# Retention score operands: the high and low parts of the rotated q and k, and the paired view over them, placed in one SBUF allocation

A Trainium2 kernel in raw Bass, reviewed for correctness before it was run.

## The reference

~~~python
import math
import jax
import jax.numpy as jnp
from jax import lax
import numpy as np
import jax, jax.numpy as jnp
D_MODEL = 2048
BATCH = 1
SEQ = 256
DEPTH = 1
D_MIX = D_MODEL
D_POOL = D_MIX // 2
POOL_WINDOWS = (2, 4, 8, 16)
N_POOL_GROUPS = len(POOL_WINDOWS)
POOL_GROUP = D_POOL // N_POOL_GROUPS
D_ATTN = D_MIX - D_POOL
HEAD_DIM = 128
N_HEADS = D_ATTN // HEAD_DIM
IDX_HEADS = 16
IDX_DIM = 64
TOPK_MAX = 256
Q_BLOCK = 128
D_FF = 5632
CONV_WIDTH = 3
EPS = 1e-6
D_IN = D_POOL + 3 * D_ATTN + IDX_HEADS * IDX_DIM + IDX_DIM + IDX_HEADS
def rmsnorm(x, g):
    xf = x.astype(jnp.float32)
    y = xf * lax.rsqrt(jnp.mean(xf * xf, axis=-1, keepdims=True) + EPS)
    return (y * g.astype(jnp.float32)).astype(x.dtype)
def pool_mixer(u, pool_w, pool_scale):
    B, S, C = u.shape
    uf = u.astype(jnp.float32)
    csum = jnp.concatenate([jnp.zeros((B, 1, C), jnp.float32), jnp.cumsum(uf, axis=1)], axis=1)
    t = jnp.arange(S)
    outs = []
    for gi, w in enumerate(POOL_WINDOWS):
        lo = jnp.maximum(t + 1 - w, 0)
        cnt = (t + 1 - lo).astype(jnp.float32)[None, :, None]
        c_g = csum[:, :, gi * POOL_GROUP:(gi + 1) * POOL_GROUP]
        mean = (c_g[:, 1:] - c_g[:, lo]) / cnt
        outs.append(mean - uf[:, :, gi * POOL_GROUP:(gi + 1) * POOL_GROUP])
    d = jnp.stack(outs, axis=2).astype(u.dtype)
    y = jnp.einsum('bsgc,gcd->bsgd', d, pool_w).reshape(B, S, C)
    return y * pool_scale
def dsa_attention(q, k, v, q_idx, k_idx, w_idx):
    B, S, H, Dh = q.shape
    topk = min(TOPK_MAX, S // 4)
    n_blocks = S // Q_BLOCK
    key_pos = jnp.arange(S)
    scale = Dh ** -0.5
    neg = jnp.finfo(jnp.float32).min
    def one_block(blk):
        start = blk * Q_BLOCK
        qb = lax.dynamic_slice_in_dim(q, start, Q_BLOCK, axis=1)
        qib = lax.dynamic_slice_in_dim(q_idx, start, Q_BLOCK, axis=1)
        wb = lax.dynamic_slice_in_dim(w_idx, start, Q_BLOCK, axis=1)
        q_pos = start + jnp.arange(Q_BLOCK)
        rel = jax.nn.relu(jnp.einsum('bthd,bsd->bths', qib.astype(jnp.float32), k_idx.astype(jnp.float32)))
        iscore = jnp.einsum('bths,bth->bts', rel, wb.astype(jnp.float32))
        causal = key_pos[None, :] <= q_pos[:, None]
        iscore = jnp.where(causal[None], iscore, neg)
        _, sel = lax.top_k(iscore, topk)
        valid = sel <= q_pos[None, :, None]
        k_sel = jax.vmap(lambda kb, ib: kb[ib])(k, sel)
        v_sel = jax.vmap(lambda vb, ib: vb[ib])(v, sel)
        s = jnp.einsum('bthd,btjhd->bhtj', qb, k_sel).astype(jnp.float32) * scale
        s = jnp.where(valid[:, None], s, neg)
        p = jax.nn.softmax(s, axis=-1).astype(v.dtype)
        return jnp.einsum('bhtj,btjhd->bthd', p, v_sel)
    out = lax.map(one_block, jnp.arange(n_blocks, dtype=jnp.int32))
    return jnp.transpose(out, (1, 0, 2, 3, 4)).reshape(B, S, H * Dh)
def conv_ffn(h, w_up, conv_w, conv_b, w_down):
    B, S, _ = h.shape
    up = h @ w_up
    up_p = jnp.pad(up, ((0, 0), (CONV_WIDTH - 1, 0), (0, 0)))
    c = conv_b + sum(conv_w[j] * up_p[:, j:j + S] for j in range(CONV_WIDTH))
    gate, val = jnp.split(c, 2, axis=-1)
    return (jax.nn.silu(gate) * val) @ w_down
def first_inputs(seed: int = 0) -> dict:
    key = jax.random.key(seed)
    ks = jax.random.split(key, 14)
    f32 = jnp.float32
    nrm = lambda k, shape, s: jax.random.normal(k, shape, f32) * s
    return {
        "x": nrm(ks[0], (BATCH, SEQ, D_MODEL), 1.0),
        "attn_norm_g": 1.0 + nrm(ks[1], (D_MODEL,), 0.02),
        "w_in": nrm(ks[2], (D_MODEL, D_IN), D_MODEL ** -0.5),
        "pool_w": nrm(ks[3], (N_POOL_GROUPS, POOL_GROUP, POOL_GROUP), POOL_GROUP ** -0.5),
        "pool_scale": 1.0 + nrm(ks[4], (D_POOL,), 0.02),
        "q_norm_g": 1.0 + nrm(ks[5], (HEAD_DIM,), 0.02),
        "k_norm_g": 1.0 + nrm(ks[6], (HEAD_DIM,), 0.02),
        "w_out": nrm(ks[7], (D_MIX, D_MODEL), D_MIX ** -0.5),
        "ffn_norm_g": 1.0 + nrm(ks[8], (D_MODEL,), 0.02),
        "w_up": nrm(ks[9], (D_MODEL, 2 * D_FF), D_MODEL ** -0.5),
        "conv_w": nrm(ks[10], (CONV_WIDTH, 2 * D_FF), CONV_WIDTH ** -0.5),
        "conv_b": nrm(ks[11], (2 * D_FF,), 0.01),
        "w_down": nrm(ks[12], (D_FF, D_MODEL), D_FF ** -0.5),
    }
def first_block(x, attn_norm_g, w_in, pool_w, pool_scale, q_norm_g, k_norm_g, w_out,
              ffn_norm_g, w_up, conv_w, conv_b, w_down):
    B, S, _ = x.shape
    for _layer in range(DEPTH):
        h = rmsnorm(x, attn_norm_g)
        z = h @ w_in
        o = 0
        u_pool = z[..., o:o + D_POOL]; o += D_POOL
        q = z[..., o:o + D_ATTN].reshape(B, S, N_HEADS, HEAD_DIM); o += D_ATTN
        k = z[..., o:o + D_ATTN].reshape(B, S, N_HEADS, HEAD_DIM); o += D_ATTN
        v = z[..., o:o + D_ATTN].reshape(B, S, N_HEADS, HEAD_DIM); o += D_ATTN
        q_idx = z[..., o:o + IDX_HEADS * IDX_DIM].reshape(B, S, IDX_HEADS, IDX_DIM); o += IDX_HEADS * IDX_DIM
        k_idx = z[..., o:o + IDX_DIM]; o += IDX_DIM
        w_idx = z[..., o:o + IDX_HEADS] * (IDX_HEADS ** -0.5) * (IDX_DIM ** -0.5)
        q = rmsnorm(q, q_norm_g)
        k = rmsnorm(k, k_norm_g)
        y_pool = pool_mixer(u_pool, pool_w, pool_scale)
        y_attn = dsa_attention(q, k, v, q_idx, k_idx, w_idx)
        x = x + jnp.concatenate([y_pool, y_attn], axis=-1) @ w_out
        x = x + conv_ffn(rmsnorm(x, ffn_norm_g), w_up, conv_w, conv_b, w_down)
    return x
DEPTH_2 = 2
N_MIXERS = 2
N_FOX_LAYERS = (DEPTH_2 + 1) // 2
N_RET_LAYERS = DEPTH_2 // 2
FOX_HEAD_DIM = 128
FOX_HEADS = D_MODEL // FOX_HEAD_DIM
FOX_WIDTH = FOX_HEADS * FOX_HEAD_DIM
FOX_BLOCK = 128
FOX_IN_COLS = 4 * FOX_WIDTH + FOX_HEADS
RET_QK_DIM = 256
RET_HEADS = D_MODEL // RET_QK_DIM
RET_V_DIM = 2 * RET_QK_DIM
RET_QK_WIDTH = RET_HEADS * RET_QK_DIM
RET_V_WIDTH = RET_HEADS * RET_V_DIM
RET_CHUNK = 128
RET_IN_COLS = 2 * RET_QK_WIDTH + 2 * RET_V_WIDTH
ROPE_BASE = 10000.0
LN_EPS = 1e-5
GN_EPS = 1e-6
QK_EPS = 1e-6
DEEPNORM_ALPHA = (2.0 * DEPTH_2) ** 0.25
DEEPNORM_BETA = (8.0 * DEPTH_2) ** -0.25
def layer_norm(x, g, b):
    xf = x.astype(jnp.float32)
    mu = jnp.mean(xf, axis=-1, keepdims=True)
    var = jnp.mean(jnp.square(xf - mu), axis=-1, keepdims=True)
    y = (xf - mu) * lax.rsqrt(var + LN_EPS) * g.astype(jnp.float32) + b.astype(jnp.float32)
    return y.astype(x.dtype)
def rms_norm(x, g):
    xf = x.astype(jnp.float32)
    y = xf * lax.rsqrt(jnp.mean(jnp.square(xf), axis=-1, keepdims=True) + QK_EPS) * g.astype(jnp.float32)
    return y.astype(x.dtype)
def group_norm_heads(x):
    mu = jnp.mean(x, axis=-1, keepdims=True)
    var = jnp.mean(jnp.square(x - mu), axis=-1, keepdims=True)
    return (x - mu) * lax.rsqrt(var + GN_EPS)
def rotary(t):
    S, d = t.shape[1], t.shape[-1]
    inv_freq = ROPE_BASE ** (-jnp.arange(0, d, 2, dtype=jnp.float32) / d)
    ang = jnp.arange(S, dtype=jnp.float32)[:, None] * inv_freq[None, :]
    cos = jnp.cos(ang)[None, :, None, :]
    sin = jnp.sin(ang)[None, :, None, :]
    t1, t2 = t[..., : d // 2], t[..., d // 2:]
    return jnp.concatenate([t1 * cos - t2 * sin, t1 * sin + t2 * cos], axis=-1)
def fox_branch(x, w_in, b_f, q_gain, k_gain, w_out):
    B, S, _ = x.shape
    proj = jnp.einsum('bsd,de->bse', x, w_in)
    q, k, v, gate, f_logit = jnp.split(
        proj, [FOX_WIDTH, 2 * FOX_WIDTH, 3 * FOX_WIDTH, 4 * FOX_WIDTH], axis=-1)
    def heads(t):
        return t.reshape(B, S, FOX_HEADS, FOX_HEAD_DIM).transpose(0, 2, 1, 3)
    q = rms_norm(heads(q), q_gain)
    k = rms_norm(heads(k), k_gain)
    v = heads(v)
    log_f = jax.nn.log_sigmoid((f_logit + b_f).astype(jnp.float32))
    c = jnp.cumsum(log_f, axis=1).transpose(0, 2, 1)
    n_blocks = S // FOX_BLOCK
    q_blocks = q.reshape(B, FOX_HEADS, n_blocks, FOX_BLOCK, FOX_HEAD_DIM).transpose(2, 0, 1, 3, 4)
    c_blocks = c.reshape(B, FOX_HEADS, n_blocks, FOX_BLOCK).transpose(2, 0, 1, 3)
    key_pos = jnp.arange(S)
    scale = FOX_HEAD_DIM ** -0.5
    def attend_block(args):
        qb, cb, blk = args
        s = jnp.einsum('bhqd,bhkd->bhqk', qb, k).astype(jnp.float32) * scale
        s = s + cb[..., :, None] - c[..., None, :]
        q_pos = blk * FOX_BLOCK + jnp.arange(FOX_BLOCK)
        s = jnp.where(key_pos[None, :] <= q_pos[:, None], s, -jnp.inf)
        p = jax.nn.softmax(s, axis=-1).astype(v.dtype)
        return jnp.einsum('bhqk,bhkd->bhqd', p, v)
    o = lax.map(attend_block, (q_blocks, c_blocks, jnp.arange(n_blocks)))
    o = o.transpose(1, 0, 3, 2, 4).reshape(B, S, FOX_WIDTH)
    y = o * jax.nn.silu(gate)
    return jnp.einsum('bse,ed->bsd', y, w_out)
def retention_branch(x, w_in, w_out):
    B, S, _ = x.shape
    proj = jnp.einsum('bsd,de->bse', x, w_in)
    q, k, v, gate = jnp.split(
        proj, [RET_QK_WIDTH, 2 * RET_QK_WIDTH, 2 * RET_QK_WIDTH + RET_V_WIDTH], axis=-1)
    q = rotary(q.reshape(B, S, RET_HEADS, RET_QK_DIM).astype(jnp.float32))
    k = rotary(k.reshape(B, S, RET_HEADS, RET_QK_DIM).astype(jnp.float32)) * (RET_QK_DIM ** -0.5)
    v = v.reshape(B, S, RET_HEADS, RET_V_DIM).astype(jnp.float32)
    log_gamma = jnp.log1p(-jnp.exp2(-5.0 - jnp.arange(RET_HEADS, dtype=jnp.float32)))
    pos = jnp.arange(RET_CHUNK, dtype=jnp.float32)
    diff = pos[:, None] - pos[None, :]
    intra_decay = jnp.where(diff >= 0,
                            jnp.exp(jnp.maximum(diff, 0.0)[None] * log_gamma[:, None, None]),
                            0.0)
    query_decay = jnp.exp((pos[None, :] + 1.0) * log_gamma[:, None])
    key_decay = jnp.exp((RET_CHUNK - 1.0 - pos[None, :]) * log_gamma[:, None])
    chunk_decay = jnp.exp(RET_CHUNK * log_gamma)
    n_chunks = S // RET_CHUNK
    def chunks(t):
        return t.reshape(B, n_chunks, RET_CHUNK, RET_HEADS, t.shape[-1]).transpose(1, 0, 3, 2, 4)
    def step(R, inp):
        qc, kc, vc = inp
        inner = jnp.einsum('bhqd,bhkd->bhqk', qc, kc) * intra_decay[None]
        o = (jnp.einsum('bhqk,bhkv->bhqv', inner, vc)
             + jnp.einsum('bhqd,bhdv->bhqv', qc, R) * query_decay[None, :, :, None])
        R = (R * chunk_decay[None, :, None, None]
             + jnp.einsum('bhkd,bhkv->bhdv', kc * key_decay[None, :, :, None], vc))
        return R, o
    R0 = jnp.zeros((B, RET_HEADS, RET_QK_DIM, RET_V_DIM), jnp.float32)
    _, o = lax.scan(step, R0, (chunks(q), chunks(k), chunks(v)))
    o = o.transpose(1, 0, 3, 2, 4)
    o = group_norm_heads(o).reshape(B, S, RET_V_WIDTH).astype(gate.dtype)
    y = o * jax.nn.silu(gate)
    return jnp.einsum('bse,ed->bsd', y, w_out)
def second_inputs(seed: int = 0) -> dict:
    key = jax.random.key(seed)
    ks = jax.random.split(key, 10)
    std_in = D_MODEL ** -0.5
    fox_col_scale = jnp.ones((FOX_IN_COLS,), jnp.float32).at[2 * FOX_WIDTH:3 * FOX_WIDTH].set(DEEPNORM_BETA)
    ret_col_scale = jnp.ones((RET_IN_COLS,), jnp.float32).at[
        2 * RET_QK_WIDTH:2 * RET_QK_WIDTH + RET_V_WIDTH].set(DEEPNORM_BETA)
    x = jax.random.normal(ks[0], (BATCH, SEQ, D_MODEL), jnp.float32)
    fox_w_in = jax.random.normal(ks[1], (N_FOX_LAYERS, D_MODEL, FOX_IN_COLS), jnp.float32) * std_in * fox_col_scale
    fox_b_f = 3.0 + 0.5 * jax.random.normal(ks[2], (N_FOX_LAYERS, FOX_HEADS), jnp.float32)
    fox_q_gain = 1.0 + 0.02 * jax.random.normal(ks[3], (N_FOX_LAYERS, FOX_HEAD_DIM), jnp.float32)
    fox_k_gain = 1.0 + 0.02 * jax.random.normal(ks[4], (N_FOX_LAYERS, FOX_HEAD_DIM), jnp.float32)
    fox_w_out = (jax.random.normal(ks[5], (N_FOX_LAYERS, FOX_WIDTH, D_MODEL), jnp.float32)
                 * (FOX_WIDTH ** -0.5) * DEEPNORM_BETA)
    ret_w_in = jax.random.normal(ks[6], (N_RET_LAYERS, D_MODEL, RET_IN_COLS), jnp.float32) * std_in * ret_col_scale
    ret_w_out = (jax.random.normal(ks[7], (N_RET_LAYERS, RET_V_WIDTH, D_MODEL), jnp.float32)
                 * (RET_V_WIDTH ** -0.5) * DEEPNORM_BETA)
    ln_gain = 1.0 + 0.02 * jax.random.normal(ks[8], (DEPTH_2, D_MODEL), jnp.float32)
    ln_bias = 0.02 * jax.random.normal(ks[9], (DEPTH_2, D_MODEL), jnp.float32)
    return {"x": x, "fox_w_in": fox_w_in, "fox_b_f": fox_b_f, "fox_q_gain": fox_q_gain,
            "fox_k_gain": fox_k_gain, "fox_w_out": fox_w_out, "ret_w_in": ret_w_in,
            "ret_w_out": ret_w_out, "ln_gain": ln_gain, "ln_bias": ln_bias}
def second_block(x, fox_w_in, fox_b_f, fox_q_gain, fox_k_gain, fox_w_out, ret_w_in, ret_w_out,
              ln_gain, ln_bias):
    h = x
    for i in range(DEPTH_2):
        j = i // N_MIXERS
        if i % N_MIXERS == 0:
            y = fox_branch(h, fox_w_in[j], fox_b_f[j], fox_q_gain[j], fox_k_gain[j], fox_w_out[j])
        else:
            y = retention_branch(h, ret_w_in[j], ret_w_out[j])
        h = layer_norm(DEEPNORM_ALPHA * h + y, ln_gain[i], ln_bias[i])
    return h
def setup_inputs(seed=0):
    out = dict(first_inputs(seed))
    for name, value in second_inputs(seed + 1).items():
        if name != "x":
            out[name + "_2"] = value
    return out
def reference(
    x, attn_norm_g, w_in, pool_w, pool_scale, q_norm_g, k_norm_g, w_out, ffn_norm_g, w_up,
    conv_w, conv_b, w_down, fox_w_in_2, fox_b_f_2, fox_q_gain_2, fox_k_gain_2, fox_w_out_2,
    ret_w_in_2, ret_w_out_2, ln_gain_2, ln_bias_2,
):
    x = first_block(
        x, attn_norm_g, w_in, pool_w, pool_scale, q_norm_g, k_norm_g, w_out, ffn_norm_g, w_up,
        conv_w, conv_b, w_down,
    )
    return second_block(
        x, fox_w_in_2, fox_b_f_2, fox_q_gain_2, fox_k_gain_2, fox_w_out_2, ret_w_in_2,
        ret_w_out_2, ln_gain_2, ln_bias_2,
    )
_drawn_inputs = setup_inputs
def setup_inputs(seed=0):
    import zlib
    import numpy as np
    out = dict(_drawn_inputs(seed))
    spreads = {}
    factors = {'pool_scale': 4.675,
     'q_norm_g': 8.0,
     'k_norm_g': 8.0,
     'ffn_norm_g': 4.061,
     'conv_b': 8.0,
     'fox_b_f_2': 3.858,
     'fox_q_gain_2': 8.0,
     'fox_k_gain_2': 8.0}
    for name, (base, spread) in spreads.items():
        noise = np.random.default_rng([zlib.crc32(name.encode()), seed]).standard_normal(out[name].shape)
        drawn = base * np.exp(spread * noise) if base else spread * noise
        out[name] = jnp.asarray(drawn.astype(out[name].dtype))
    for name, factor in factors.items():
        out[name] = (out[name] * factor).astype(out[name].dtype)
    return out
~~~

## The kernel before

This version read memory that it had not written, or went out of bounds:

~~~text
RuntimeError: Attempt to read data for sbuf tensor qk_parts_55 (id: 55) accessed memory that's potentially conflicting with
  - qk_hi_53 (line 223, 
~~~

Parts that the change does not touch are left out, as marked.

~~~python
import numpy as np
import concourse.bass as bass
from concourse import mybir
from contextlib import ExitStack
F32 = mybir.dt.float32
F32R = mybir.dt.float32r
ALU = mybir.AluOpType
ACT = mybir.ActivationFunctionType
AX = mybir.AxisListType.X
P = 128
S = 256
TOK = S // P
D = 2048
KT = D // P
COL = 512
KC = 2
CH = KT // KC
NOUT = D // COL
HD = 128
EPS = 1e-6
LN_EPS = 1e-5
GN_EPS = 1e-6
NEG = -1e30
TAKEN = -3e38
D_POOL = 1024
POOL_W = (2, 4, 8, 16)
POOL_HEAD = 16
IDX_HEADS, IDX_DIM = 16, 64
TOPK = 64
ATT_HEADS = 8
D_IN = 5200
C_Q, C_K, C_V, C_QI, C_KI = 1024, 2048, 3072, 4096, 5120
NARROW = IDX_DIM + IDX_HEADS
NARROW_K = 8
FORGET_PAD = 64
FORGET_LO = 32
WARM_START, WARM_NORM = 10, 16
LONG_FIRST = 4
HELD = 8
D_FF = 5632
PAIRS = D_FF // COL
FOX_HEADS = 16
GROUP = 4
FOX_GROUPS = FOX_HEADS // GROUP
RET_HEADS, RET_QK, RET_V = 8, 256, 512
RET_PAIR = 2
RET_GROUPS = RET_HEADS // RET_PAIR
ALPHA = (2.0 * 2) ** 0.25
RAW = 4
SPLIT = 4
LEAD = SPLIT - 1
STRIDE, TAIL_STRIDE = 5, 2
TAIL = 3 * TAIL_STRIDE + 6
HALF_AT = 8
RET_STRIDE, RET_TAIL_STRIDE = 10, 8
V_LO_AT = 25
TURN_AT, RET_TURN_AT = 26, 29
QK_HI_AT, QK_LO_AT = 37, 38
TURN_PER_SLOT = 4
HEAD_LATE = 1
P_MOVES = {3: range(0, 4), 4: range(4, 8)}
GATE_AT = 1
Y_MOVE_AT, Y_PART_AT = 8, 14
QUAD = 32
OUT_PARTS = ((0, 0, D // 2), (0, D // 2, D // 2), (1, 0, D // 2), (1, D // 2, COL), (1, 3 * COL, COL))
L1_CHUNKS = 16 + 2 + 16 + 24 + 16 + 24 + 8 + 8
L1_BLOCKS = 2 + 1 + 2 + 3 + 8 + 3 + 4 + 8
FFN_IN, FFN_OUT = 2 * CH, NOUT * 2
FOX_IN, FOX_OUT = 4 * CH, NOUT * 2
RET_IN, RET_OUT = 6 * CH, NOUT * 4
FFN_0 = L1_CHUNKS
FOX_0 = FFN_0 + PAIRS * (FFN_IN + FFN_OUT)
RET_0 = FOX_0 + 1 + FOX_GROUPS * (FOX_IN + FOX_OUT)
TOTAL = RET_0 + RET_GROUPS * (RET_IN + RET_OUT)
FFN_B = L1_BLOCKS
FOX_B = FFN_B + PAIRS * 6 + 4
FOX_PER = 8
RET_B = FOX_B + 1 + FOX_GROUPS * FOX_PER + 5
INDEX_AT = {5 + k: (2 * k, 2 * k + 1) for k in range(IDX_HEADS // 2)}
POOL_AT = 14
FIRST_HALF = L1_BLOCKS % 2
class Count:
    def __init__(self, base, per=0, i=None):
        if isinstance(i, int):
            base, per, i = base + per * i, 0, None
        self.base, self.per, self.i = base, per, i
    def at(self, k=0, times=1):
        v = (self.base + k) * times
        return v if self.i is None else self.i * (self.per * times) + v
    def plus(self, k):
        return Count(self.base + k, self.per, self.i)
    def over(self, n):
        return Count(self.base // n, self.per // n, self.i)
    def some(self):
        return self.i is not None or self.base > 0
def constants():
    pen = np.zeros((P, 3 * P), np.float32)
    upper = np.where(np.arange(P)[None, :] <= np.arange(P)[:, None], 0.0, NEG).astype(np.float32)
    pen[:, 0:P] = upper
    pen[:, 2 * P:3 * P] = upper
    first = np.ones((len(POOL_W), POOL_HEAD), np.float32)
    for g, w in enumerate(POOL_W):
        first[g, 0:w - 1] = w / np.arange(1.0, w)
    inv = 10000.0 ** (-np.arange(0, RET_QK, 2, dtype=np.float32) / RET_QK)
    ang = (np.arange(S, dtype=np.float32)[:, None] * inv.astype(np.float32)[None, :]).astype(np.float32)
    rot = np.stack([np.cos(ang), np.sin(ang)]).astype(np.float32)
    rot = rot.reshape(2, TOK, P, P).transpose(2, 0, 1, 3)
    lg = np.log1p(-np.exp2(-5.0 - np.arange(RET_HEADS, dtype=np.float64)))
    diff = (np.arange(S)[None, :] - np.arange(S)[:, None]).astype(np.float64)
    dec = np.where(diff >= 0, np.exp(np.maximum(diff, 0)[None] * lg[:, None, None]), 0.0) * RET_QK ** -0.5
    dec = np.concatenate([dec[:, 0:P, :], dec[:, P:S, P:S]], axis=2).transpose(1, 0, 2)
    return {
        "ident": np.eye(P, dtype=np.float32),
        "causal": pen,
        "poolfirst": np.ascontiguousarray(np.broadcast_to(first.reshape(1, -1), (P, first.size)), dtype=np.float32),
        "rotary": np.ascontiguousarray(rot.reshape(P, -1), dtype=np.float32),
        "decay": np.ascontiguousarray(dec.reshape(P, -1), dtype=np.float32),
    }
def mixers_kernel(nc, x, x_cols, w_in_narrow, fox_w_forget, w_in, pool_w, w_out, w_up, w_down, fox_w_in, fox_b_f, fox_w_out,
                  ret_w_in, ret_w_out, ln_gain, ln_bias, vectors, taps,
                  ident_d, causal_d, poolfirst_d, rotary_d, decay_d, out):
    ctx = ExitStack()
    with ctx:
        def sb(name, shape, dt=F32):
            return ctx.enter_context(nc.sbuf_tensor(name, shape, dt))
        def sem(name):
            return ctx.enter_context(nc.semaphore(name))
        raw = sb("raw", [P, RAW, KC * COL])
        w_hi = sb("w_hi", [P, SPLIT, KC * COL], F32R)
        w_lo = sb("w_lo", [P, SPLIT, KC * COL], F32R)
        x_both = sb("x_both", [P, 2, KT, S], F32R)
        x_hi, x_lo = x_both[:, 0, :, :], x_both[:, 1, :, :]
        y_hi = sb("y_hi", [P, 8, S], F32R)
        y_lo = sb("y_lo", [P, 8, S], F32R)
        res = sb("res", [P, TOK, D])
        z_at = nc.sbuf_base
        z = sb("z", [P, 6, TOK, COL])
        squares_out = z[:, 0:4, :, :].rearrange("p b t c -> p (b t c)").rearrange("p (t d) -> p t d", t=TOK)
        qk_at = nc.sbuf_base
        qk = sb("qk", [P, TOK, 8, HD])
        tmp = sb("tmp", [P, 4 * COL])
        qT = sb("qT", [P, 2, S])
        kT = sb("kT", [P, 2, S])
        s_sb = sb("s_sb", [P, 3 * P])
        heads = sb("heads", [P, 2 * COL])
        y_sb = heads[:].rearrange("p (t c) -> p t c", t=TOK)
        y_att = heads[:, 0:S]
        p_sb = heads[:, S:S + 3 * P]
        pT = heads[:, S + 3 * P:S + 6 * P]
        pen = sb("pen", [P, 3 * P])
        top8 = sb("top8", [P, 2, 8])
        w_idx = sb("w_idx", [P, TOK, IDX_HEADS])
        ident = sb("ident_sb", [P, P])
        causal = sb("causal_sb", [P, 3 * P])
        ones = sb("ones", [P, P])
        rot = sb("rot", [P, 2, TOK, P])
        cols = sb("cols", [P, 4, P])
        gains = sb("gains", [P, 80])
        small = sb("small", [P, 4])
        pconst = sb("pconst", [P, 4])
        ssq = sb("ssq", [P, 16])
        rstd = sb("rstd", [P, 16])
        nmax = sb("nmax", [P, TOK])
        sums = sb("sums", [P, TOK])
        rinv = sb("rinv", [P, TOK])
        pool_first = sb("pool_first", [P, len(POOL_W) * POOL_HEAD])
        rs = sb("rs", [P, TOK])
        bfc = sb("bfc", [FOX_HEADS, 1])
        tq = heads[:].rearrange("p (b c) -> p b c", b=2)
        c_nat = sb("c_nat", [P, TOK * FOX_HEADS])
        cT = qT[0:FOX_HEADS, 1, :]
        stats = sb("stats", [P, TOK, 4, 6])
        mv = sb("mv", [P, TOK, 2])
        row_sums = sb("row_sums", [P, TOK, NOUT])
        row_stat = sb("row_stat", [P, TOK, 4])
        ln_sums, ln_squares = sb("ln_sums", [P, TOK, NOUT]), sb("ln_squares", [P, TOK, NOUT])
        ln_stat = sb("ln_stat", [P, 4, TOK])
        spare = z[:, 4:6, :, :].rearrange("p b t c -> p (b t c)")
        pool_in = z[:, 2:6, :, :].rearrange("p b t c -> p (b t c)")[:, 0:8 * (S + 2)].rearrange("p (f s) -> p f s", f=8)
        sum_odd = tmp[:, 0:4 * (S + 8)].rearrange("p (f s) -> p f s", f=4)
        sum_even = qk[:].rearrange("p t h c -> p (t h c)")[:, 0:4 * (S + 4)].rearrange("p (f s) -> p f s", f=4)
        gate_cols = z[:, 3, :, :].rearrange("p t c -> p (t c)").rearrange("p (f s) -> p f s", f=GROUP)
        kwT, wT, diag, rbc = (spare[:, (2 + k) * S:(3 + k) * S] for k in range(4))
        fT = spare[0:FOX_HEADS, 0:5 * S].rearrange("p (a s) -> p a s", a=5)
        table = sb("table", [P, RET_HEADS * 3 * P])
        rel = table[:, 12 * P:18 * P].rearrange("p (b c) -> p b c", b=2)
        isc = table[:, 18 * P:21 * P]
        kiT = table[:, 21 * P:23 * P]
        arena_at = nc.sbuf_base
        arena = sb("arena", [P, 6144 + KT])
        def part(at, *shape):
            n = int(np.prod(shape))
            names = "abc"[:len(shape)]
            kw = dict(zip(names, shape))
            return arena[:, at:at + n].rearrange(f"p ({' '.join(names)}) -> p {' '.join(names)}", **kw)
        qiT, poolT, pw = part(0, 8, S), part(2048, 8, S), part(4096 + KT, 8, 256)
        up = [part(a * 4 * (S + 2), 4, S + 2) for a in range(2)]
        conv = [part(2064 + a * 4 * S, 4, S) for a in range(2)]
        th = part(4112, 4, S)
        gbc = part(0, 2, D)
        att_gain, xT = arena[:, 0:KT], part(KT, KT, S)
        decay_rows = arena[:, 0:FOX_HEADS * S]
        c_dram = nc.dram_tensor("forget_sums", [FOX_HEADS, S], F32)
        rp = arena[:, 4096:6144]
        up_turned = z[:, 2:4, :, :].rearrange("p a t (f b c) -> p a t f b c", f=4, b=P // QUAD)
        qkT = qk[:].rearrange("p t h c -> p (t h c)").rearrange("p (g s) -> p g s", g=8)
        def squares_of(buffer):
            return buffer.rearrange("p (t g b c) -> p t g b c", t=TOK, g=8, b=P // QUAD)
        fox_turned, ret_turned = squares_of(spare), squares_of(rp)
        p_turned = kT[:].rearrange("p a s -> p (a s)")[:, 0:3 * P].rearrange("p (c b q) -> p c b q", c=3, b=P // QUAD)
        def p_square(k):
            a, b = k // 4, k % 4
            out = pT[QUAD * b:QUAD * (b + 1)].rearrange("p (c a q) -> p c a q", c=3, a=4)[:, :, a]
            return out, p_turned[QUAD * a:QUAD * (a + 1), :, b, :]
        gate_turned = z[:, 4, :, :].rearrange("p t (f b c) -> p t f b c", f=GROUP, b=P // QUAD)
        y_turned = z[:, 4:6, :, :].rearrange("p h t (k b c) -> p h t k b c", k=4, b=P // QUAD)
        y_cols = heads[:].rearrange("p (k s) -> p k s", k=4)
        def square(squares, k, g0, n):
            b, a = k % 4, k // 4
            out = qkT[QUAD * b:QUAD * (b + 1), g0:g0 + n, :].rearrange("p g (t a c) -> p t a g c", t=TOK, a=4)[:, :, a]
            return out, squares[QUAD * a:QUAD * (a + 1), :, g0:g0 + n, b, :]
        def rounded(name, at, *shape):
            return nc.alloc_sbuf_tensor_at(name, [P, *shape], F32R, offset=at)
        v_hi = rounded("v_hi", z_at + 2 * TOK * COL * 4, RET_PAIR, TOK, COL)
        v_lo = rounded("v_lo", arena_at, RET_PAIR, TOK, COL)
        s_hi, s_lo = (rounded(n, arena_at + D * 4 + k * 3 * P * 4, 3 * P) for k, n in enumerate(("s_hi", "s_lo")))
        qk_hi, qk_lo = rounded("qk_hi", arena_at + 4096 * 4, 8, S), rounded("qk_lo", qk_at, 8, S)
        apart = (arena_at - qk_at) // 4 + 4096
        qk_parts = rounded("qk_parts", arena_at + (4096 + 8 * S - 2 * apart) * 4, 2, apart)[:, :, apart - 8 * S:]\
            .rearrange("p a (g s) -> p a g s", g=8)
        acc_banks = ctx.enter_context(nc.psum_tensor("acc", [P, 4, COL], F32))
        mix_banks = ctx.enter_context(nc.psum_tensor("mix", [P, 4, COL], F32))
        acc = [[acc_banks[:, 2 * b + t, :] for t in range(TOK)] for b in range(2)]
        M = [mix_banks[:, b, :] for b in range(4)]
        G_FFN, G_POOL, G_Q, G_K, G_FQ, G_FK, G_LG, G_LB = 0, 16, 24, 25, 26, 27, 28, 44
        G_FOX4 = 60
        VECTORS = 68
        raw_full = [sem(f"raw_full{k}") for k in range(RAW)]
        hi_done, lo_done = sem("hi_done"), sem("lo_done")
        used = sem("used")
        drained = [sem("drained0"), sem("drained1")]
        x_full, c_full = [sem(f"x_full{k}") for k in range(CH)], sem("c_full")
        rows_full = sem("rows_full")
        g_full, v_full, b_full = sem("g_full"), sem("v_full"), sem("b_full")
        first_raw, first_x, first_hi, first_lo = (sem("first_" + n) for n in ("raw", "x", "hi", "lo"))
        second_raw = sem("second_raw")
        xn_ready = sem("xn_ready")
        ssq_done = sem("ssq_done")
        xt_mm, xt_hi, xt_lo = sem("xt_mm"), sem("xt_hi"), sem("xt_lo")
        ones_set, first_row = sem("ones_set"), sem("first_row")
        dve = sem("dve_chain")
        dve_n = [0]
        idx_mm, qi_copied = sem("idx_mm"), sem("qi_copied")
        half_done, half_copied, half_out = sem("half_done"), sem("half_copied"), sem("half_out")
        rel_mm, rel_sb, rel_add = sem("rel_mm"), sem("rel_sb"), sem("rel_add")
        d_full, rbc_mm, rbc_sb, ki_part, ki_full, w_full = (sem(n) for n in (
            "diag_full", "rbc_mm", "rbc_sb", "ki_part", "ki_full", "w_full"))
        xt_aff, ln_centred, ln_scaled = (sem(n) for n in ("xt_aff", "ln_centred", "ln_scaled"))
        ln_shift, ln_row, ln_square = sem("ln_shift"), sem("ln_row"), sem("ln_square")
        ln_first_t, ln_first_hi, ln_first_aff, ln_first_lo = (sem("ln_first_" + n) for n in ("t", "hi", "aff", "lo"))
        f_rows = sem("f_rows")
        c_ready, out_ready = sem("c_ready"), sem("out_ready")
        pooled, py_mm, py_hi, py_lo = (sem(n) for n in ("pooled", "py_mm", "py_hi", "py_lo"))
        out_sem = sem("out_sem")
        row_mm, row_add, row_mean = sem("row_mm"), sem("row_add"), sem("row_mean")
        row_var, row_eps, row_pow, row_centred = (sem("row_" + n) for n in ("var", "eps", "pow", "centred"))
        f_step, f_mm = sem("f_step"), sem("f_mm")
        want, got, added, pc = sem("power_want"), sem("power_got"), sem("power_added"), sem("power_const")
        W_RET = 4 + FOX_GROUPS + 1
        class Att:
            def __init__(self, p):
                self.gated = sem(p + "gated")
                self.tanh = sem(p + "tanh")
                self.masked, self.inverse = sem(p + "masked"), sem(p + "inverse")
                if p == "fox_":
                    self.turned, self.q_moved, self.k_moved = (sem(p + n) for n in ("turned", "q_moved", "k_moved"))
                    self.gate_moved, self.p_step = sem(p + "gate_moved"), sem(p + "p_step")
                else:
                    self.normed, self.qk_mm, self.qk_sb = (sem(p + n) for n in ("normed", "qk_mm", "qk_sb"))
                self.biased = sem(p + "biased")
                self.s_mm, self.maxed, self.exped = sem(p + "s_mm"), sem(p + "maxed"), sem(p + "exped")
                self.p_mm, self.p_sb = sem(p + "p_mm"), sem(p + "p_sb")
                self.normal, self.y_sb = sem(p + "normal"), sem(p + "y_sb")
                self.y_mm, self.y_hi, self.y_lo = sem(p + "y_mm"), sem(p + "y_hi"), sem(p + "y_lo")
        att, fox = Att("att_"), Att("fox_")
        r_rot, r_gated, r_tanh = sem("r_rot"), sem("r_gated"), sem("r_tanh")
        r_chain, r_rot_chain, fox_norm = sem("r_chain"), sem("r_rot_chain"), sem("fox_norm")
        ln_full = sem("ln_full")
        r_turned, r_qk_act, r_s_mm, r_st, r_o_mm = (sem("r_" + n) for n in ("turned", "qk_act", "s_mm", "st", "o_mm"))
        r_qk_lo = sem("r_qk_lo")
        r_v_lo, r_s_parts = sem("r_v_lo"), sem("r_s_parts")
        r_t, r_y, r_y_mm, r_hi, r_lo = (sem("r_" + n) for n in ("t", "y", "y_mm", "hi", "lo"))
        r_y_turned, r_y_moved = sem("r_y_turned"), sem("r_y_moved")
        u_turned, u_up, u_aff, u_c1, u_conv = ([sem(f"u_{n}{a}") for a in range(2)]
                                               for n in ("turned", "up", "aff", "c1", "conv"))
        u_copied = sem("u_copied")
        u_tanh, u_r, u_act, u_hi, u_lo = (sem("u_" + n) for n in ("tanh", "r", "act", "hi", "lo"))
        def flat(a):
            return a.rearrange("p f s -> p (f s)")
        def tiles(w):
            return w.rearrange("(k p) c -> p k c", p=P)
        w_in_v, w_out_v, w_up_v, w_down_v = tiles(w_in), tiles(w_out), tiles(w_up), tiles(w_down)
        fox_in_v, fox_out_v = fox_w_in.rearrange("j (k p) c -> p (j k) c", p=P), tiles(fox_w_out[0])
        ret_in_v, ret_out_v = tiles(ret_w_in[0]), tiles(ret_w_out[0])
        def block_out(eng, blk):
            eng.wait_ge(drained[blk.base % 2], blk.plus(2).over(2).at())
        def all_out(eng, blk):
            eng.wait_ge(drained[0], blk.plus(1).over(2).at())
            eng.wait_ge(drained[1], blk.over(2).at())
        def parts(g):
            j = g.base - (TOTAL - HELD)
            if g.i is None and 0 <= j < HELD - SPLIT:
                hi, lo, k = (y_hi, y_lo, 4 * j) if j < 2 else (x_hi, x_lo, 4 * j)
                return (a[:, k:k + 4, :].rearrange("p k s -> p (k s)") for a in (hi, lo))
            return w_hi[:, g.base % SPLIT, :], w_lo[:, g.base % SPLIT, :]
        def row_bank(nb):
            return acc[(nb // 2 + RET_B) % 2][nb % 2][:]
        block = ctx.enter_context(nc.Block())
        @block.sync
        def _(sp):
            def chunk(g, src, kk=KC, n=COL):
                if g.base >= RAW or g.i is not None:
                    sp.wait_ge(lo_done, g.at(1 - RAW))
                slot = g.base % RAW
                sp.dma_start(raw[:, slot, 0:kk * n].rearrange("p (k c) -> p k c", k=kk), src)\
                    .then_inc(raw_full[slot], 16)
            def in_block(g, w_v, c0, n=COL, kk=KC, first=0):
                for c in range(first, KT // kk):
                    chunk(g.plus(c), w_v[:, c * kk:(c + 1) * kk, bass.ds(c0, n)], kk, n)
                return g.plus(KT // kk)
            def out_blocks(g, w_v, k0, kt):
                for n in range(NOUT):
                    for c in range(kt // KC):
                        chunk(g.plus(n * (kt // KC) + c),
                              w_v[:, bass.ds(k0 + c * KC, KC), n * COL:(n + 1) * COL])
                return g.plus(NOUT * kt // KC)
            x_v = x[0].rearrange("(t p) d -> p t d", p=P)
            g = Count(0)
            xc_v = x_cols[:, KT:].rearrange("p (k s) -> p k s", k=KT)
            def x_rows(k):
                c = slice(k * COL, (k + 1) * COL)
                sp.dma_start(res[:, :, c], x_v[:, :, c]).then_inc(rows_full, 16)
            for k, s in ((0, first_raw), (1, raw_full[0])):
                sp.dma_start(raw[:, 0, k * COL:(k + 1) * COL], w_in_v[:, k, C_QI:C_QI + COL]).then_inc(s, 16)
            for c in range(2 * CH):
                k = c % CH
                if 0 < c < CH:
                    sp.dma_start(xT[:, c * KC:(c + 1) * KC, :], xc_v[:, c * KC:(c + 1) * KC, :]).then_inc(x_full[c], 16)
                if c == 1:
                    for j, s in ((0, second_raw), (1, raw_full[1])):
                        sp.dma_start(raw[:, 1, j * COL:(j + 1) * COL], w_in_v[:, KC + j, C_QI:C_QI + COL]).then_inc(s, 16)
                elif c > 0:
                    chunk(g.plus(c), w_in_v[:, k * KC:(k + 1) * KC, bass.ds(C_QI + c // CH * COL, COL)])
                if c in (5, 7, 9, 11):
                    x_rows((c - 5) // 2)
            g = g.plus(2 * CH)
            for c in range(KT // NARROW_K):
                chunk(g.plus(c), w_in_narrow.rearrange("p (k c) -> p k c", k=KT)
                      [:, c * NARROW_K:(c + 1) * NARROW_K, :], NARROW_K, NARROW)
            g = g.plus(KT // NARROW_K)
            g = in_block(g, w_in_v, 0)
            g = in_block(g, w_in_v, COL)
            for c in (C_Q, C_K, C_V):
                g = in_block(g, w_in_v, c)
            g = out_blocks(g, w_out_v, 0, 4)
            g = out_blocks(g, w_out_v, 4, 4)
            for c in (C_Q, C_K, C_V):
                g = in_block(g, w_in_v, c + COL)
            g = out_blocks(g, w_out_v, 8, 4)
            g = out_blocks(g, w_out_v, 12, 2)
            g = out_blocks(g, w_out_v, 14, 2)
            assert g.base == FFN_0
            def ffn_in(g, i):
                g = in_block(g, w_up_v, i * COL)
                return in_block(g, w_up_v, i * COL + D_FF)
            per = FFN_IN + FFN_OUT
            ffn_in(g, 0)
            with sp.Fori(1, PAIRS) as i:
                g = ffn_in(Count(FFN_0 + FFN_IN - per, per, i), i)
                out_blocks(g, w_down_v, i * 4 - 4, 4)
            for half in range(2):
                out_blocks(Count(FOX_0 - FFN_OUT + 4 * half), w_down_v, 4 * PAIRS - 4 + 2 * half, 2)
            def fox_block(g, j):
                for c in range(CH):
                    chunk(g.plus(c), fox_in_v[:, bass.ds(j * KT + c * KC, KC), :])
                return g.plus(CH)
            g = fox_block(Count(FOX_0), 0)
            chunk(g, fox_w_forget.rearrange("p (k c) -> p k c", k=KT), KT, FORGET_PAD)
            g = g.plus(1)
            for b in range(1, 4):
                g = fox_block(g, b * NOUT)
            per = FOX_IN + FOX_OUT
            with sp.Fori(1, FOX_GROUPS) as i:
                g = Count(FOX_0 + 1 + FOX_IN - per, per, i)
                for b in range(4):
                    g = fox_block(g, i + b * NOUT)
                out_blocks(g, fox_out_v, i * 4 - 4, 4)
            for half in range(2):
                out_blocks(Count(RET_0 - FOX_OUT + 4 * half), fox_out_v, 4 * FOX_GROUPS - 4 + 2 * half, 2)
            def ret_in(g, i):
                g = in_block(g, ret_in_v, i * COL)
                g = in_block(g, ret_in_v, i * COL + D)
                for b in range(4):
                    g = in_block(g, ret_in_v, i * (2 * COL) + 2 * D + (b // 2) * 2 * D + (b % 2) * COL)
                return g
            per = RET_IN + RET_OUT
            ret_in(Count(RET_0), 0)
            with sp.Fori(1, RET_GROUPS) as i:
                g = ret_in(Count(RET_0 + RET_IN - per, per, i), i)
                out_blocks(g, ret_out_v, i * 8 - 8, 8)
            out_blocks(Count(TOTAL - RET_OUT), ret_out_v, 8 * RET_GROUPS - 8, 4)
            out_blocks(Count(TOTAL - HELD), ret_out_v, 8 * RET_GROUPS - 4, 4)
            def store(k, t, c, n):
                sp.wait_ge(out_ready, k + 1)
                sp.dma_start(out[0, t * P:(t + 1) * P, c:c + n], res[:, t, c:c + n]).then_inc(out_sem, 16)
            for k, (t, c, n) in enumerate(OUT_PARTS):
                store(k, t, c, n)
            sp.wait_ge(out_sem, 16 * len(OUT_PARTS))
        @block.gpsimd
        def _(pool):
            def load(dst, src, s):
                pool.dma_start(dst, src).then_inc(s, 16)
            def power(k, o, i_, eps, folded=0):
                pool.wait_ge(want, k.at(1))
                n = i_.shape[1]
                c = 0 if eps == EPS else 1
                nc.gpsimd.tensor_tensor(o, i_, pconst[:, c:c + 1].to_broadcast([P, n]), ALU.add).then_inc(added, 1)
                pool.wait_ge(added, k.at(1 - folded))
                nc.gpsimd.tensor_tensor(o, o, pconst[:, 2:3].to_broadcast([P, n]), ALU.pow).then_inc(got, 1)
            def rows_power(k):
                power(Count(k), rs[:], ssq[:, 0:TOK], EPS)
# ... lines 432 to 490 left out
        def _(pe):
# ... lines 492 to 672 left out
            ATT_AT = {0: "T", 1: "S", 3: "PT", 4: "V"}
            SQUARES_AT = {1: "S", 6: "VS"}
# ... lines 675 to 826 left out
            B = Count(FFN_B)
# ... lines 828 to 883 left out
            def ret_step(what, n, h, group, blk0, tail):
                if what == "S":
# ... lines 886 to 892 left out
                    for dt in range(2):
                        q, k = 2 * h + dt, 4 + 2 * h + dt
                        mm(M[2][:, 0:S], qk_hi[:, k, early], qk_hi[:, q, :], dt == 0, False)
                        mm(M[2][:, 0:S], qk_hi[:, k, early], qk_lo[:, q, :], False, False)
                        mm(M[2][:, 0:S], qk_lo[:, k, early], qk_hi[:, q, :], False, dt == 1)
                    for dt in range(2):
                        q, k = 2 * h + dt, 4 + 2 * h + dt
                        mm(low_high, qk_hi[:, k, late], qk_parts[:, :, q, late], dt == 0, False)
                        done = mm(low_high[:, 0, :], qk_lo[:, k, late], qk_hi[:, q, late], False, dt == 1)
                    done.then_inc(r_s_mm, 1)
                elif what == "O":
# ... lines 904 to 986 left out
        def _(act):
# ... lines 988 to 1145 left out
            def ret_move(group):
                def step(s):
# ... lines 1148 to 1154 left out
                    if s == QK_HI_AT:
                        act.wait_ge(r_qk_act, group.at(0, 2) + 1)
                        for g in range(0, 8, 4):
                            done = a_(qk_hi[:, g:g + 4, :], qkT[:, g:g + 4, :], ACT.Copy)
                        done.then_inc(r_qk_act, 1)
                return step
# ... lines 1161 to 1522 left out
        def _(v):
            V = nc.vector
# ... lines 1525 to 1666 left out
            NORM_LINKS = 6
# ... lines 1668 to 2181 left out
            def rotate(group, zr):
                ch = Chain(r_rot_chain, group, 7)
                def step(s):
                    if s == QK_LO_AT:
                        v.wait_ge(r_qk_act, group.at(1, 2))
                        for x in range(0, 8, 4):
                            done = V.tensor_tensor(qk_lo[:, x:x + 4, :], qkT[:, x:x + 4, :], qk_hi[:, x:x + 4, :], ALU.subtract)
                        done.then_inc(r_qk_lo, 1)
                    if s in (26, 28):
# ... lines 2191 to 2376 left out
NAMES = ["w_in", "pool_w", "w_out", "w_up", "w_down", "fox_w_in_2", "fox_b_f_2", "fox_w_out_2",
         "ret_w_in_2", "ret_w_out_2", "ln_gain_2", "ln_bias_2"]
def kernel(**inputs):
# ... lines 2380 to 2399 left out
    arrays["in_vectors"] = np.ascontiguousarray(np.concatenate([np.asarray(v).reshape(-1, P) for v in (
        inputs["ffn_norm_g"], inputs["pool_scale"], inputs["q_norm_g"], inputs["k_norm_g"],
        inputs["fox_q_gain_2"], inputs["fox_k_gain_2"], inputs["ln_gain_2"][0], inputs["ln_bias_2"][0])]
        + [np.tile(np.asarray(inputs[n]).reshape(-1, QUAD), (1, P // QUAD)) for n in ("fox_q_gain_2", "fox_k_gain_2")]).T)
# ... lines 2404 to 2406 left out
    for name, a in arrays.items():
        args.append(nc.dram_tensor(name, a.shape, mybir.dt.from_np(a.dtype), kind="ExternalInput").ap())
    args.append(nc.dram_tensor("y", (1, S, D), F32, kind="ExternalOutput").ap())
# ... lines 2410 to 2413 left out
~~~

## The change

The retention scores multiply q and k that are split into a rounded high part and a low remainder. For the late keys, one matmul streams the low and high parts of q together through a view with two planes. The change allocates a single tensor whose last 2048 columns in each plane fall on the two existing buffers, and takes `qk_lo` and `qk_hi` as its planes 0 and 1. ScalarE, VectorE and TensorE then all reach these bytes through the same tensor.

~~~diff
--- before.py
+++ after.py
@@ -223,12 +223,12 @@
             return nc.alloc_sbuf_tensor_at(name, [P, *shape], F32R, offset=at)
         v_hi = rounded("v_hi", z_at + 2 * TOK * COL * 4, RET_PAIR, TOK, COL)
         v_lo = rounded("v_lo", arena_at, RET_PAIR, TOK, COL)
         s_hi, s_lo = (rounded(n, arena_at + D * 4 + k * 3 * P * 4, 3 * P) for k, n in enumerate(("s_hi", "s_lo")))
-        qk_hi, qk_lo = rounded("qk_hi", arena_at + 4096 * 4, 8, S), rounded("qk_lo", qk_at, 8, S)
         apart = (arena_at - qk_at) // 4 + 4096
         qk_parts = rounded("qk_parts", arena_at + (4096 + 8 * S - 2 * apart) * 4, 2, apart)[:, :, apart - 8 * S:]\
             .rearrange("p a (g s) -> p a g s", g=8)
+        qk_lo, qk_hi = qk_parts[:, 0, :, :], qk_parts[:, 1, :, :]
         acc_banks = ctx.enter_context(nc.psum_tensor("acc", [P, 4, COL], F32))
         mix_banks = ctx.enter_context(nc.psum_tensor("mix", [P, 4, COL], F32))
         acc = [[acc_banks[:, 2 * b + t, :] for t in range(TOK)] for b in range(2)]
         M = [mix_banks[:, b, :] for b in range(4)]
~~~

## The check

The check is the build for the chip, then a run in the instruction-level simulator with its race detector on. The run must end, and the outputs must be finite and agree with the reference within bounds. The ways it can end:

A. it passes
B. a data race: two accesses to the same memory (SBUF, PSUM or DRAM) that nothing orders, a PSUM bank conflict among them
C. a semaphore race: a wait that different increments can meet, or an increment or clear that is not ordered with a wait and can change what the wait sees
D. deadlock or hang: instructions wait on each other for ever, whether the build finds the cycle, the simulator stops, or the run times out
E. NaN or inf turns up in an output or on the way
F. wrong values: finite, but they differ from the reference by more than the check allows
G. a read of memory that was never written or still holds another tile's data, or an access out of bounds
H. the build refuses the kernel: no space, an operand or instruction that the hardware rules do not allow, or a check of the builder such as low-precision accumulation
I. the chip stops the program with an error

## The review, before the run

**Addresses.** With `apart = (arena_at - qk_at) // 4 + 4096`, the allocation starts `4096 + 2048 - 2*apart` elements from `arena_at`. The slice `[:, :, apart - 8 * S:]` keeps the last 2048 elements of each plane.
- Plane 0 starts at `4096 - apart`, which is `-(arena_at - qk_at)/4`, so exactly `qk_at`.
- Plane 1 starts at 4096, the old `qk_hi` offset and the start of `rp`.

`qk_lo, qk_hi = qk_parts[:, 0, :, :], qk_parts[:, 1, :, :]` therefore names the planes in the right order, and no address moves.

**Bounds and step.** The tensors from `raw` to `z` take 139,264 bytes. Those from `qk` to `table` take about 48,050, so `apart` is about 16,100 elements.
- The start is about 83,000 bytes above the start of `raw`, which is positive. The end is at arena element 6144, inside `[P, 6144 + KT]`.
- The plane step is below 32,768, the value that the Trainium skill's page "SBUF — State Buffer" gives as too large for the step field.
- The later dimensions stay inside the partition row of the same tensor.

**The earlier failure.** ACT wrote `qk_hi`, DVE wrote `qk_lo`, and PE read the same bytes as `qk_parts`, a third tensor. The simulator refused that read.
- Now `a_(qk_hi[:, g:g + 4, :], ...)` and `V.tensor_tensor(qk_lo[:, x:x + 4, :], ...)` write through `qk_parts`, and every shown PE operand reads through it.
- Both loops cover 0:4 and 4:8, so all eight rows of both planes are written before the `qk_parts[:, :, q, late]` read.
- The rest of the large allocation is never addressed, so the tensors between the planes keep their bytes.

**In-place subtraction.** `qk_lo` lies on `qkT`, which is still read through tensor `qk`. Each instruction reads and writes the same elements at the same places. The half written first is not read by the second instruction. ACT has read `qkT` before this, because DVE waits with `v.wait_ge(r_qk_act, group.at(1, 2))`, that is 2·(group+1). ACT's own wait is 2·group+1, and its increment supplies the second count.

**Reuse over groups.** `rp` and `qkT` are rewritten through `arena` and `qk` in the next group. Those writes take the bytes back before any read through `arena` or `qk`. The addresses and semaphores match the version before, so the ordering against PE is unchanged by this edit. The waits at the head of the score step are in lines not shown.

**PSUM.** The early group uses 256 columns of `M[2]`. `low_high` evidently takes another 2·128, which fills one 512-column bank if it is the rest of `M[2]`.
- The second group's start clears written-bits over the bank but not data, as the skill's page "PSUM — Partial Sum Buffer" states. The early group is already complete.
- With dt 0, the paired matmul sets both halves. The `qk_lo` by `qk_hi` matmul then adds into half 0, and dt 1 adds to both.
- Half 0 collects the two cross terms and half 1 the high-high term, which matches planes low, high.
- The closing flag is on half 0 only. That page says the flag has no effect on the chip.

**Build.** `qk_parts` is an access pattern. Indexing it with an integer and then slices is ordinary, as with `x_both[:, 0, :, :]`. The dtype remains F32R and the free shapes are unchanged.

**Least trust.** The code that reads `low_high` afterwards deserves the least. It must add the two halves with at most one PSUM tensor input per VectorE instruction, and it lies in lines not shown. The earlier run stopped at the paired read, so nothing after it has been exercised. A checker that bounded the paired read by its first and last byte would also object. The earlier message argues against that: it named `qk_hi` first, and not one of the many lower-numbered tensors lying between the planes.

Chances: A 0.74, B 0.07, C 0.01, D 0.02, E 0.02, F 0.05, G 0.05, H 0.03, I 0.01.

Forecast: A

## The result

The version passed the check.

## Why

The earlier run decides where the difficulty lay. The simulator refused a read of `qk_parts_55` as "potentially conflicting with" `qk_hi_53`. At that point the operand's bytes were reached through three allocations, besides `qk` and `arena` underneath: ScalarE wrote `qk_hi`, VectorE wrote `qk_lo`, and TensorE read both through `qk_parts`. The address arithmetic was already the one used now.

**One owner for the bytes.** `qk_lo, qk_hi = qk_parts[:, 0, :, :], qk_parts[:, 1, :, :]` makes both writers and the paired reader use one tensor. Had only one of the two names been moved, the paired read would still meet bytes written through another allocation, the situation of the earlier message. That half-change is not run.

**The addresses stay put.** The allocation starts at arena element 4096 + 2048 − 2·`apart`, and the last 2048 elements of each plane are kept.
- Plane 0 begins at 4096 − `apart`, which is `qk_at`. Plane 1 begins at arena element 4096, the start of `rp`.
- The listed tensors between `qk` and `arena` hold about 12,010 elements, so `apart` is about 16,100. The allocation then starts about 83,000 bytes above the start of `raw` and ends at arena element 6144, inside `[P, 6144 + KT]`.
- `v_lo` fills arena elements 0 to 2047, and `s_hi` with `s_lo` elements 2048 to 2815. Neither touches plane 1.

**The order of the planes.** Plane 0 lies on `qkT`. If the two names were exchanged, ScalarE's copy would round `qkT` in place, and the later subtraction would read the rounded values twice and give zero. The low terms would vanish and the products would keep only the rounded precision. In the simulator, that later read of `qkT` through `qk` would also meet bytes written through `qk_parts` and might be refused first; the exchange is not run.

**Order between the engines.** ScalarE copies at step 37 and increments `r_qk_act`. VectorE subtracts at step 38 behind `v.wait_ge(r_qk_act, group.at(1, 2))`, a count of 2·(group + 1), which ScalarE's increment completes. So `qkT` is still whole when the high part is taken. The subtraction overwrites its own input element by element, and its second instruction reads a different half.

**All of it is written.** Both engines walk rows 0 to 3 and 4 to 7, so every row that `qk_parts[:, :, q, late]` reads has been written in that group.

**Reuse.** `rp` and `qkT` are written again through `arena` and `qk` in later groups. The pass covers all four retention groups, with the race detector on, so the change of owner and the waits before it were accepted there.

**What stays open.** The tool message is cut off, so it does not show whether `qk_lo` would have been listed as well. The exact rule by which the simulator assigns bytes to a tensor is inferred from one refusal and one pass. TensorE's waits and the reader of `low_high` lie in lines left out; the pass speaks for them only as a whole.

## On a chip

The paired operand is an F32R moving operand with a later step of about 16,100 elements; the Trainium skill's page "SBUF — State Buffer" measures a bfloat16 moving operand with a later step of one whole row, which leaves the tensor's row. Here the step is half the row of `qk_parts`, so the view stays inside that row and does not rest on that reading; F32R is not among the page's measured dtypes. The step is below the 32,768 that the page says fails at code generation, and nothing shown is a run on a chip.

## The review in hindsight

The review was right. The deciding step was to solve the offset formula for each plane, find `qk_at` and arena element 4096, and conclude that no address moved and only the owning tensor changed. With that, the one known failure had a direct cure, and the edit left the ordering as it was in the version before, which had itself stopped at the paired read.

It also weighed a checker that bounds the paired read by its first and last byte. It answered this from the earlier message, which, before it breaks off, named `qk_hi` first and not one of the lower-numbered tensors in between; the pass agrees with that answer.

One gap is real. The review checked that the planes are named in the right order, but did not say what the order protects. `qk_lo` must be the plane on `qkT`, because the high part has to survive beside the full value until the subtraction. The place it trusted least, the reader of `low_high`, raised no objection in the run.

## What to carry to other kernels

When one instruction must read two distant buffers as one operand, write both buffers through the same allocation as the reader: here three overlapping allocations for the two writers and the reader were refused, and one for all of them passed, although it still overlaps `qk` and `arena`. In such a change, solve the offset formula for the first element of every plane and compare it with the old addresses. Then check which plane lies on the source buffer, and that the step and the end of the view stay within the rules for an operand.
